# A change to a kernel

A Trainium2 kernel in raw Bass. Each change is traced through the code before it is run; then its result is given, and at the end why.

## The inputs

From the reference program:

~~~python
D_MODEL = 1024
BATCH = 1
SEQ = 512
DEPTH = 1
DEC_BATCH = 8
DEC_SEQ = 4
PAST_LEN = 2048
PAGE_SIZE = 128
HEAD_DIM = 64
HEADS_PER_GROUP = 8
DIL_GROUPS = ((128, 1), (512, 4), (2048, 16))
N_DIL = len(DIL_GROUPS)
N_ATTN_HEADS = N_DIL * HEADS_PER_GROUP
ATTN_WIDTH = N_ATTN_HEADS * HEAD_DIM
ATTN_OUT = HEADS_PER_GROUP * HEAD_DIM
ROT_DIM = HEAD_DIM // 4
ROPE_THETA = 500000.0
QUERY_BLOCK = 128
CONV_WIDTH = D_MODEL
CONV_K = 3
N_EXPERT_GROUPS = 4
EXPERTS_PER_GROUP = 4
TOP_K_IN_GROUP = 2
D_EXPERT = 512
RMS_EPS = 1e-6
IN_COLS = 3 * CONV_WIDTH + 3 * ATTN_WIDTH + 2 * D_MODEL
kernel_name = 'hybrid_conv_dilattn_hmoe_step'
~~~

The reference program's inputs, by name, type and shape:

~~~text
x_prompt: float32 [1, 512, 1024]
x_sample: float32 [8, 4, 1024]
cache_k1: float32 [1, 8, 128, 8, 64]
cache_v1: float32 [1, 8, 128, 8, 64]
cache_k2: float32 [1, 8, 512, 8, 64]
cache_v2: float32 [1, 8, 512, 8, 64]
cache_k3: float32 [1, 8, 2048, 8, 64]
cache_v3: float32 [1, 8, 2048, 8, 64]
state_conv: float32 [1, 8, 2, 1024]
c_prompt: float32 [1, 1024]
c_sample: float32 [8, 1024]
norm1_g: float32 [1, 1024]
norm2_g: float32 [1, 1024]
normf_g: float32 [1024]
w_ada: float32 [1, 1024, 6144]
b_ada: float32 [1, 6144]
w_in: float32 [1, 1024, 9728]
conv_w: float32 [1, 3, 1024]
w_conv_out: float32 [1, 1024, 1024]
w_attn_out: float32 [1, 512, 1024]
w_o: float32 [1, 1024, 1024]
w_rg: float32 [1, 1024, 4]
b_rg: float32 [1, 4]
w_re: float32 [1, 1024, 16]
b_re: float32 [1, 16]
w1: float32 [1, 4, 4, 1024, 512]
w3: float32 [1, 4, 4, 1024, 512]
w2: float32 [1, 4, 4, 512, 1024]
~~~

## The kernel

This version passes the check below. Parts that the changes do not touch are left out, as marked.

~~~python
from contextlib import ExitStack
import concourse.bass as bass
from concourse import mybir
F32 = mybir.dt.float32
F32R = mybir.dt.float32r
BF16 = mybir.dt.bfloat16
U16 = mybir.dt.uint16
I32 = mybir.dt.int32
ALU = mybir.AluOpType
ACT = mybir.ActivationFunctionType
AX = mybir.AxisListType
P = 128
D = 1024
KC = D // P
SEQ = 512
DEC_B, DEC_T = 8, 4
NS = DEC_B * DEC_T
NT = SEQ + NS
HALF = NT // 2
TILES = SEQ // P
HD = 64
HEADS = 8
GROUPS = 3
AC = HEADS * HD // P
WINDOWS = (128, 512, 2048)
SCALE = HD ** -0.5
EPS = 1e-6
NEG = -3.0e38
NE, DE = 16, 512
# ... lines 30 to 41 left out
C_P = 4 * KC
D_P = KC
A0, C0 = B_P, B_P + A_P
D0 = C0 + C_P
N_P = D0 + D_P
RING = 4
# ... lines 48 to 57 stand in the diff
UNITS = TILES
# ... lines 59 to 68 stand in the diff
    prompt_kv = ((k1_p, v1_p), (k2_p, v2_p), (k3_p, v3_p))
# ... lines 70 to 74 left out
    class Region:
        def __init__(self, at):
            self.at = at
        def __call__(self, name, shape, dt=F32):
            n = 2 if dt in (BF16, U16) else 4
            for s in shape[1:]:
                n *= s
            t = nc.alloc_sbuf_tensor_at(name, shape, dt, offset=self.at)
            self.at += -(-n // 32) * 32
            assert self.at <= top, (name, self.at, top)
            return t
    keep = Region(base)
    ident = keep("ident", [P, P])
    small = keep("small", [P, 96])
# ... lines 89 to 95 stand in the diff
    last2 = keep("last2", [P, KC, 2 + 2 * DEC_B])
    stat = keep("stat", [P, 8])
    rstd = keep("rstd", [P, 8])
# ... lines 99 to 101 left out
    adar = Region(yb_at)("adar", [P, RING, 2, BLOCK])
    yb = keep("yb", [P, KC, NT])
    hHi = keep("hHi", [P, KC, NT], F32R)
    hraw = Region(keep.at)("hraw", [P, KC, NT])
    hLo = keep("hLo", [P, KC, NT], F32R)
    wraw = keep("wraw", [P, RING, KC, P])
    whi = keep("whi", [P, RING, KC, P], F32R)
    wlo = keep("wlo", [P, RING, KC, P], F32R)
    c_region = keep.at
    QB = keep("QB", [P, GROUPS, AC, DEC_B, NS])
# ... lines 112 to 139 left out
    nb = r("nb", [P, 2])
# ... lines 141 to 175 left out
    ybHi = Region(toks_at)("ybHi", [P, KC, NT], F32R)
    ybLo = Region(yb_at)("ybLo", [P, KC, NT], F32R)
# ... lines 178 to 189 stand in the diff
    h2_at = r.at
    mixHi = r("mixHi", [P, KC, NT], F32R)
    bcp = r("bcp", [P, KC, P])
    bcs = r("bcs", [P, KC, NS])
    op = r("op", [P, 2, NT])
# ... lines 195 to 232 stand in the diff
    xgT = r("xgT", [P, 2, KC, TS])
# ... lines 234 to 240 left out
    r = Region(h2_at)
    e2Hi = r("e2Hi", [P, FC, D], F32R)
# ... lines 243 to 251 stand in the diff
    yb2 = r("yb2", [P, TILES + 1, D])
    junk3 = r("junk3", [P, D])
    psum = nc.alloc_psum_tensor("psum", [P, 8, 512], F32)
# ... lines 255 to 265 left out
    w1_v = w1[0].rearrange("g e (k p) f -> (g e) p k f", p=P)
    w3_v = w3[0].rearrange("g e (k p) f -> (g e) p k f", p=P)
    w2_v = w2[0].rearrange("g e (k p) f -> (g e) p k f", p=P)
    xp_v = x_prompt[0].rearrange("(n b a) d -> a b n d", b=4, a=TILES)
    yp_v = y_prompt[0].rearrange("(n b a) d -> a b n d", b=4, a=TILES)
    xall_v = x_prompt[0].rearrange("(n b a) d -> b n a d", b=4, a=TILES)
    xs_v = x_sample.rearrange("b q d -> (b q) d")
    ys_v = y_sample.rearrange("b q d -> (b q) d")
    def ada_source(nb, j):
        return wada[:, 2 * j:2 * j + 2, BLOCK * nb:BLOCK * nb + BLOCK]
# ... lines 276 to 294 left out
    SHIFTS = []
# ... lines 296 to 306 left out
        src = caches[0][kv][0, :, DEC_T:].rearrange("b r h d -> b (r h d)")
# ... lines 308 to 348 left out
        c, r_ = divmod(G - SLOTS_B, SLOTS_B)
# ... lines 350 to 353 left out
    with ExitStack() as ctx:
        def sem(name):
            return ctx.enter_context(nc.semaphore(name))
# ... lines 357 to 359 left out
        ada_in = [sem(f"ada_in{k}") for k in range(4)]
# ... lines 361 to 367 left out
        ada_pe = sem("ada_pe")
        ada_ev = sem("ada_ev")
        mrow_done = sem("mrow_done")
        mT_pe = sem("mT_pe")
        sq_done = sem("sq_done")
        ms_done = sem("ms_done")
        sqrt_done = sem("sqrt_done")
# ... lines 375 to 383 left out
        grp = sem("grp")
        bank_free = [sem("bank_free0"), sem("bank_free1")]
# ... lines 386 to 434 left out
        g_lo = sem("g_lo")
        xr_in = sem("xr_in")
        late_in = sem("late_in")
        op_done = sem("op_done")
        opT_pe = sem("opT_pe")
        x2_half = sem("x2_half")
        x2_done = sem("x2_done")
        op_half = sem("op_half")
# ... lines 443 to 455 stand in the diff
        pos_pe = sem("pos_pe")
# ... lines 457 to 462 left out
        e1_in = [sem("e1_in0"), sem("e1_in1")]
        e3_in = [sem("e3_in0"), sem("e3_in1")]
        e2_in = [sem("e2_in0"), sem("e2_in1")]
# ... lines 466 to 505 left out
        def _(sp):
# ... lines 507 to 542 left out
            for m in range(RING, C0):
# ... lines 544 to 546 left out
                if m == RING:
                    sp.wait_ge(ada_pe, len(ADA_FIRST))
# ... lines 549 to 556 stand in the diff
                if m < SHIFTS_AB + RING:
                    dst, src = SHIFTS[m - RING]
                    sp.dma_start(dst, src).then_inc(shift_out, 16)
# ... lines 560 to 583 left out
            with sp.Fori(0, KC - 1) as f:
                for j in range(RING):
                    shift_v3(bass.ds(f, 1), j)
                    sp.wait_ge(lo_done, 4 * f + (C0 + j + 1))
                    src, dst = branch_source(j, bass.ds(f * P + P, P))
                    sp.dma_start(dst, src).then_inc(raw_in[j], 16)
            for m in range(D0, N_P):
# ... lines 591 to 629 stand in the diff
            sp.dma_start(xg[:, 0, :], x_rows[2 * TS:3 * TS, :]).then_inc(xg_in[0], 16)
            with sp.Fori(1, pairs) as jp:
                for q in range(2):
                    e = sp.value_load(tab[0:1, bass.ds(2 * jp + q, 1)], min_val=0, max_val=NE - 1)
                    sp.wait_ge(a_pe, 2 * jp + (q - 1))
                    sp.dma_start(e1[:, q], w1_v[bass.ds(e, 1)].rearrange("e p k f -> (e p) k f")).then_inc(e1_in[q], 16)
# ... lines 636 to 656 left out
        def _(pe):
# ... lines 658 to 666 left out
            def modulation(bank, ring):
                for kk in range(2):
                    for j in range(RING):
                        mm = pe.matmul(psum[NS * j:NS * j + NS, bank, :], cT[:, 2 * j + kk, :], ring[:, j, kk, :],
                                       start=(kk == 0), stop=(kk == 1))
                mm.then_inc(ada_pe, 1)
# ... lines 673 to 698 left out
            for i in range(1, 4):
# ... lines 700 to 712 stand in the diff
                mm.then_inc(grp, 1)
# ... lines 714 to 889 left out
            def mixed_T(f):
                pe.wait_ge(op_done, f + 1)
                if f >= 1:
                    pe.wait_ge(x2_half, f)
                    pe.wait_ge(x2_done, f)
# ... lines 895 to 908 stand in the diff
                    src, rows_n = (bcp, P) if f % 2 else (bcs, NS)
                    for k in range(KC):
# ... lines 911 to 956 stand in the diff
                for s in range(tt + 1):
                    kk = P if s < TILES else NS
                    pe.matmul(psum[0:n, 5, 16 * tt:16 * tt + 16], (ones_b if s < tt else tri_b)[0:kk, 0:n],
                              chosen[0:kk, s, :], start=(s == 0), stop=(s == tt))
            for s in range(TILES + 1):
                kk = P if s < TILES else NS
# ... lines 963 to 976 stand in the diff
            pe.sem_inc(ye_pe, 4)
            pe.sem_inc(xgT_pe, 1)
            def rows_T(slot):
                for k in range(KC):
# ... lines 981 to 987 stand in the diff
                for q in range(2):
# ... lines 989 to 1015 left out
        def _(act):
# ... lines 1017 to 1145 left out
            with act.Fori(0, KC) as f:
                for j in range(RING):
                    split_hi(None, (j + LEAD) % RING, 16 * f + 16 * ((C0 + j + LEAD) // RING + 1), 8 * f + 2 * (C0 + j))
                    for t in range(2):
                        act.wait_ge(grp, 8 * f + (2 * (C0 + j) + t + 1))
# ... lines 1151 to 1153 left out
                            act.wait_ge(g_m1, 2 * f + (t + 3))
# ... lines 1155 to 1180 stand in the diff
            act.activation(rs1[:, 0], rs1[:, 11], ACT.Exp).then_inc(rt_act, 1)
# ... lines 1182 to 1225 left out
        def _(dve):
            local = [0]
            def own(ins):
                local[0] += 1
                ins.then_inc(dve_local, 1)
                dve.wait_ge(dve_local, local[0])
# ... lines 1232 to 1495 left out
            with dve.Fori(0, KC) as f:
                for j in range(RING):
                    split_lo((j + LEAD) % RING, 4 * f + (C0 + j + LEAD + 1))
                    for t in range(2):
# ... lines 1500 to 1502 left out
                        if j == 3:
# ... lines 1504 to 1512 left out
                            dve.tensor_scalar(hi, gmx[:, t, :], 1.0, None, ALU.mult).then_inc(g_hi, 1)
                            dve.wait_ge(g_hi, 2 * f + (t + 1))
                            dve.tensor_tensor(mixLo[:, bass.ds(f, 1), cols].rearrange("p k n -> p (k n)"),
                                              gmx[:, t, :], hi.bitcast(F32), ALU.subtract).then_inc(g_lo, 1)
            own(dve.tensor_scalar(A2[:, :, :], modT[:, 4 * KC:5 * KC, :], 1.0, None, ALU.add))
            own(dve.tensor_tensor(A2[:, :, :], A2[:, :, :], small[:, 56:64].unsqueeze(2).to_broadcast([P, KC, 9]),
# ... lines 1519 to 1525 stand in the diff
                cols = slice(P * f, P * f + P)
                dve.tensor_tensor(x2[:, 0:TILES, cols], psum[:, 2 + f % 2, :].rearrange("p (a n) -> p a n", n=P),
# ... lines 1528 to 1533 stand in the diff
                f = m - D0
# ... lines 1535 to 1537 left out
                for t in range(2):
                    dve.wait_ge(grp, 2 * m + t + 1)
# ... lines 1540 to 1542 left out
                    if t == 1:
                        ins.then_inc(op_half, 1)
                        ins = dve.tensor_tensor(op[:, f % 2, SEQ:NT].rearrange("p (b q) -> p b q", q=DEC_T),
# ... lines 1546 to 1557 stand in the diff
                        dve.tensor_copy(bcp[:, :, :], prm[:, :, 0:1].to_broadcast([P, KC, P])).then_inc(bc_done, 1)
                    else:
# ... lines 1560 to 1606 stand in the diff
            first_best(lg[:, :, 0:4], 0, 3, 2, 3, 4)
# ... lines 1608 to 1618 left out
            for r_ in range(2):
                own(dve.tensor_tensor(onehot[:, r_].rearrange("p t (g e) -> p t g e", g=4),
# ... lines 1621 to 1633 stand in the diff
            own(dve.scalar_tensor_tensor(onehot[:, 3], before, float(TS), ends[:, 5].unsqueeze(1).to_broadcast([P, 5, NE]),
                                         ALU.is_ge, ALU.mult))
            own(dve.tensor_tensor(onehot[:, 3], onehot[:, 3], cst[:, 80:80 + NE].unsqueeze(1).to_broadcast([P, 5, NE]),
# ... lines 1637 to 1646 stand in the diff
            own(dve.tensor_reduce(eidf[:, 0:TABLE], cmpt[:, :, :], AX.X, ALU.add))
# ... lines 1648 to 1653 left out
            own(dve.tensor_reduce(eidf[:, 47:48], eidf[:, 32:32 + more], AX.X, ALU.add))
# ... lines 1655 to 1666 stand in the diff
            dve.wait_ge(rt_act, 2)
# ... lines 1668 to 1674 left out
            def rows_T_copy(slot):
                dve.tensor_copy(xgT[:, slot, 0:4, :].rearrange("p k n -> p (k n)"), psum[:, 0, 0:4 * TS])\
                   .then_inc(xgT_ev, 1)
                dve.tensor_copy(xgT[:, slot, 4:8, :].rearrange("p k n -> p (k n)"), psum[:, 1, 0:4 * TS])\
# ... lines 1679 to 1690 stand in the diff
                        cols = slice(512 * n, 512 * n + 512)
                        dve.wait_ge(hi_done, 4 * jp + (N_P + 2 * q + n + 1))
# ... lines 1693 to 1704 left out
                    dve.tensor_tensor(hidLo[:, q].rearrange("p f n -> p (f n)"), h_q, hi.bitcast(F32),
                                      ALU.subtract).then_inc(g_lo, 1)
                    dve.wait_ge(xgT_pe, 2 * jp + (q + 3))
                    rows_T_copy(1 - q)
# ... lines 1709 to 1715 stand in the diff
                if tt <= TILES:
# ... lines 1717 to 1722 left out
                if tt:
                    dve.wait_ge(f_sq, a + 1)
                    dve.tensor_scalar(stat[0:m, a:a + 1], stat[0:m, a:a + 1], 1.0 / D, EPS, ALU.mult, ALU.add)\
                       .then_inc(ms_done, 1)
# ... lines 1727 to 1733 stand in the diff
        @block.gpsimd
        def _(pool):
            pool.memset(zrow[:, :], 0.0).then_inc(zrow_done, 1)
            pool.wait_ge(ada_pe, len(ADA_FIRST))
# ... lines 1738 to 1793 left out
            for g in range(GROUPS):
                for kv, src in enumerate((kn_rows, vn_rows)):
                    dst = sample_kv[g][kv][0, :, WINDOWS[g] - DEC_T:].rearrange("b q h d -> b (q h d)")
                    pool.dma_start(dst, src[g].rearrange("(b q) n -> b (q n)", q=DEC_T)).then_inc(tail_out, 16)
            pool.wait_ge(lt_ev, 2)
            pool.dma_start(conv_p[0, 0], ltok[0:2, :]).then_inc(conv_out, 16)
            pool.dma_start(conv_s[0].rearrange("b r c -> (b r) c"), ltok[2:18, :]).then_inc(conv_out, 16)
# ... lines 1801 to 1810 stand in the diff
            pairs = pool.value_load(tab[0:1, TABLE:TABLE + 1], min_val=NE // 2, max_val=MAX_PAIRS)
# ... lines 1812 to 1814 left out
            for tt in range(TILES + 1):
                n = P if tt < TILES else NS
                for r_, dst in enumerate((ya, yb2)):
# ... lines 1818 to 1824 stand in the diff
                pool.tensor_tensor(x2[0:n, tt, :], x2[0:n, tt, :], tokt[0:n, 0, :], ALU.mult).then_inc(f_y, 1)
# ... lines 1826 to 1833 left out
def _constants():
# ... lines 1835 to 1868 left out
        own = (new // DEC_T)[None, :] == 4 * half + j[:, None]
# ... lines 1870 to 1876 left out
    small[:, 32:32 + TABLE] = np.arange(TABLE) - NE
# ... lines 1878 to 1889 stand in the diff
    import numpy as _np
# ... lines 1891 to 1904 left out
~~~

## The check

Each version is built for the chip and then run in the instruction-level simulator with its race detector on. The run must end, and the outputs must be finite and agree with the reference within bounds. A version can fail by a data race, a semaphore race, a deadlock, NaN or inf, wrong values, a read of memory that it has not written, or a refusal by the build. The simulator fills memory that was never written with NaN and refuses most reads of bytes that still belong to an earlier tile. The race detector takes semaphore waits and drains, with what follows from them, as order. Queue order serves between TensorE's matmuls and transposes, except in the row-tile case below; on another engine it does not order a compute instruction's write after an earlier compute instruction's read, whatever the distance. It also counts as data races, when nothing orders them, two engines on one PSUM bank and 32-partition quadrant, reads included; two matmuls from different row tiles of one tiling mode into one bank and quadrant; and two Pool instructions in which different Q7 cores both read or both write the same 16 partitions, the cores being counted from each operand's start partition. A wait on an engine's compute instruction covers its earlier compute instructions. Most reads of SBUF or PSUM bytes last written under another tensor's name are refused, padding included.

## Change 1, to the kernel above

~~~diff
--- before.py
+++ after.py
@@ -48,10 +48,8 @@
 LEAD = 3
 BLOCK = 512
 ADA_FIRST = (0, 2, 1, 3)
-ADA_MID = (4, 5, 6, 7, 8, 9)
-ADA_LAST = (10, 11)
-ADA_LEAD = 2
-ADA_AT = {5 * i + 3: nb for i, nb in enumerate(ADA_MID)}
+ADA_MID = (4, 5, 6, 7, 8, 9, 10, 11)
+ADA_AT = {4 * i + 3: nb for i, nb in enumerate(ADA_MID)}
 SLOTS_B = 2 * 9
 UNIT_SLOTS = 4
 DEC_G0 = 2 * 46
@@ -59,10 +57,12 @@
 KEYS_P = SEQ + 2 * P
 KEYS_S = 2 * SEQ + P + GROUPS * NS
 ROT = 8
+XA_AT = {3: (0,), 4: (1,), 5: (2, 3), 6: (4, 5), 7: (6,)}
+XA_BANK = (7, 5, 6, 0, 1, 7, 5, 6)
 def _build(nc, x_prompt, x_sample, cache_k1, cache_v1, cache_k2, cache_v2, cache_k3, cache_v3,
            state_conv, c_prompt, c_sample, norm1_g, norm2_g, normf_g, w_ada, b_ada, w_in, conv_w,
            w_conv_out, w_attn_out, w_o, w_rg, b_rg, w_re, b_re, w1, w3, w2,
-           k_ident, k_tri, k_sel, k_small, k_ropec, k_ropes, k_maskp, k_masks,
+           k_ident, k_tri, k_small, k_ropec, k_ropes, k_maskp, k_masks,
            y_prompt, y_sample, k1_p, v1_p, k2_p, v2_p, k3_p, v3_p, conv_p,
            k1_s, v1_s, k2_s, v2_s, k3_s, v3_s, conv_s):
     caches = ((cache_k1, cache_v1), (cache_k2, cache_v2), (cache_k3, cache_v3))
@@ -89,7 +89,7 @@
     fold = keep("fold", [P, 32])
     cT = keep("cT", [P, KC, 32])
     stT = keep("stT", [P, KC, 2 * DEC_B])
-    modT = keep("modT", [P, 5 * KC, 9])
+    modT = keep("modT", [P, 6 * KC, 9])
     mrow = keep("mrow", [P, BLOCK])
     A1 = keep("A1", [P, KC, 9])
     A2 = keep("A2", [P, KC, 9])
@@ -178,12 +178,13 @@
     r = Region(c_region)
     mixLo = r("mixLo", [P, KC, NT], F32R)
     x2_at = r.at
+    oHi = r("oHi", [P, AC, NT], F32R)
+    oLo = r("oLo", [P, AC, NT], F32R)
+    assert r.at >= x2_at + TILES * D * 4
     gyc = r("gyc", [P, 2, HALF])
     gsg = r("gsg", [P, 2, HALF])
     gm1 = r("gm1", [P, 2, HALF])
     gmx = r("gmx", [P, 2, HALF])
-    oHi = r("oHi", [P, AC, NT], F32R)
-    oLo = r("oLo", [P, AC, NT], F32R)
     r = Region(x2_at)
     x2 = r("x2", [P, TILES + 1, D])
     tokt = r("tokt", [P, 3, D])
@@ -195,38 +196,40 @@
     assert r.at <= toks_at
     r = Region(toks_at)
     toks = r("toks", [NS, 3, D])
-    wr = r("wr", [P, KC, 20])
+    wr = r("wr", [P, KC, 32])
     tri = r("tri", [P, P])
     tri_b = r("tri_b", [P, P], BF16)
     ones_b = r("ones_b", [P, P], BF16)
     br = r("br", [P, 20])
     cst = r("cst", [P, 96])
-    sel = r("sel", [P, P + NS])
     sqp = r("sqp", [P, TILES + 1, KC])
-    sqj_at = r.at
     sqj = r("sqj", [P, TILES + 1, P], BF16)
-    lgT = Region(sqj_at)("lgT", [20, 2, P])
+    slotf = r("slotf", [P, 2, 5])
+    sloti = r("sloti", [P, 2, 5], I32)
+    cw = r("cw", [P, 2, 5])
+    shx = r("shx", [P, P + NS])
+    brb = r("brb", [P, 2, 20])
     r = Region(h2_at)
     h2 = r("h2", [P, TILES + 1, D])
     lg_at = r.at
     lg = r("lg", [P, 5, 20])
-    rt = r("rt", [P, 24, 5, 4])
+    rt = r("rt", [P, 14, 5, 4])
     rs1 = r("rs1", [P, 12, 5])
     onehot = r("onehot", [P, 4, 5, NE])
     chosen = r("chosen", [P, 5, NE], BF16)
     cmp6 = r("cmp6", [P, NE, COUNT_STEPS])
     ends = r("ends", [P, 7, NE])
+    upto = Region(r.at)("upto", [P, NE, NE])
     cmpt = r("cmpt", [1, TABLE, NE])
     eidf = r("eidf", [1, TABLE + 16])
     tab = r("tab", [1, TABLE + 4], I32)
-    slotf = r("slotf", [P, 2, 5])
-    sloti = r("sloti", [P, 2, 5], I32)
-    cw = r("cw", [P, 2, 5])
     assert r.at <= toks_at
     r = Region(oT_at)
-    e1 = r("e1", [P, 2, KC, DE])
-    e3 = r("e3", [P, 2, KC, DE])
+    e13 = r("e13", [P, 2, 2, KC, DE])
+    e1, e3 = e13[:, :, 0], e13[:, :, 1]
     e2_at = r.at
+    xa = Region(e2_at - (TILES + 1) * D * 4)("xa", [P, TILES + 1, D])
+    lgr = Region(e2_at - NT * 4)("lgr", [P, NT])
     e2 = r("e2", [P, 2, FC, D])
     h2T_at = r.at
     xg = r("xg", [TS, 2, D])
@@ -243,9 +246,7 @@
     hidHi = r("hidHi", [P, FC, TS], F32R)
     assert r.at <= lg_at
     r = Region(h2T_at)
-    h2T = r("h2T", [P, 2, KC, P])
-    gate2 = r("gate2", [P, D])
-    adar2 = r("adar2", [P, RING, 2, BLOCK])
+    xaT = r("xaT", [P, KC, NT])
     assert r.at <= x2_at
     r = Region(oT_at)
     ya = r("ya", [P, TILES + 1, D])
@@ -443,13 +444,18 @@
         bc_done = sem("bc_done")
         bcT_pe = sem("bcT_pe")
         bcT_ev = sem("bcT_ev")
+        wr_pad = sem("wr_pad")
         ss2_done = sem("ss2_done")
         h2_done = sem("h2_done")
-        h2T_pe = sem("h2T_pe")
-        h2T_ev = sem("h2T_ev")
+        xa_done = sem("xa_done")
+        xaT_pe = sem("xaT_pe")
+        xaT_act = sem("xaT_act")
+        xaT_dve = sem("xaT_dve")
+        shw_pe = sem("shw_pe")
+        shw_ev = sem("shw_ev")
+        lr_pe = sem("lr_pe")
+        lr_ev = sem("lr_ev")
         lg_pe = sem("lg_pe")
-        lgT_ev = sem("lgT_ev")
-        lgT_pe = sem("lgT_pe")
         rt_dve = sem("rt_dve")
         rt_act = sem("rt_act")
         oh_done = sem("oh_done")
@@ -549,8 +555,9 @@
                     for j in range(RING):
                         sp.dma_start(adar[:, j], ada_source(ADA_MID[0], j)).then_inc(ada_in[0], 16)
                 for j in range(RING):
-                    if ADA_AT.get(m - ADA_LEAD - j, ADA_MID[0]) != ADA_MID[0]:
-                        nb = ADA_AT[m - ADA_LEAD - j]
+                    lead = 3 + (j + 1) // 2
+                    if ADA_AT.get(m - lead, ADA_MID[0]) != ADA_MID[0]:
+                        nb = ADA_AT[m - lead]
                         if j == 0:
                             sp.wait_ge(ada_pe, nb)
                         sp.dma_start(adar[:, j], ada_source(nb, j)).then_inc(ada_in[0], 16)
@@ -591,39 +598,35 @@
                 sp.wait_ge(lo_done, m - RING + 1)
                 sp.dma_start(wraw[:, m % RING], piece_source(m)).then_inc(raw_in[m % RING], 16)
                 if m == D0 + RING - 1:
+                    sp.wait_ge(grp, 2 * (D0 - 1))
+                    for a in (0, 2):
+                        for b in range(4):
+                            sp.dma_start(x2[32 * b:32 * b + 32, a:a + 2, :], xall_v[b][:, a:a + 2, :]).then_inc(xr_in, 16)
+                if m == N_P - 2:
                     sp.wait_ge(grp, 2 * D0)
                     sp.wait_ge(g_lo, 2 * KC)
-                    for a in range(TILES):
-                        for b in range(4):
-                            sp.dma_start(x2[32 * b:32 * b + 32, a, :], xp_v[a, b]).then_inc(xr_in, 16)
                     sp.dma_start(x2[0:NS, TILES, :], xs_v).then_inc(xr_in, 16)
+                    sp.wait_ge(wr_pad, 1)
+                    sp.dma_start(wr[:, :, 0:4], w_rg[0].rearrange("(k p) n -> p k n", p=P)).then_inc(late_in, 16)
+                    sp.dma_start(wr[:, :, 4:20], w_re[0].rearrange("(k p) n -> p k n", p=P)).then_inc(late_in, 16)
             sp.dma_start(tri[:, :], k_tri).then_inc(late_in, 16)
             sp.dma_start(cst[:, :], k_small).then_inc(late_in, 16)
-            sp.dma_start(sel[:, :], k_sel).then_inc(late_in, 16)
-            sp.dma_start(wr[:, :, 0:4], w_rg[0].rearrange("(k p) n -> p k n", p=P)).then_inc(late_in, 16)
-            sp.dma_start(wr[:, :, 4:20], w_re[0].rearrange("(k p) n -> p k n", p=P)).then_inc(late_in, 16)
             sp.dma_start(br[:, 0:4], b_rg.to_broadcast([P, 4])).then_inc(late_in, 16)
             sp.dma_start(br[:, 4:20], b_re.to_broadcast([P, 16])).then_inc(late_in, 16)
             sp.dma_start(e1[:, 0], w1_v[0]).then_inc(e1_in[0], 16)
             sp.dma_start(e3[:, 0], w3_v[0]).then_inc(e3_in[0], 16)
-            sp.dma_start(e1[:, 1], w1_v[1]).then_inc(e1_in[1], 16)
             for j in range(RING):
                 shift_v3(slice(KC - 1, KC), j)
             sp.wait_ge(grp, 2 * N_P)
-            sp.dma_start(gate2[0:NS, :], b_ada[0:1, 5 * D:6 * D].to_broadcast([NS, D])).then_inc(late_in, 16)
-            for j in range(RING):
-                sp.dma_start(adar2[:, j], ada_source(ADA_LAST[0], j)).then_inc(ada_in[0], 16)
             sp.dma_start(e2[:, 0], w2_v[0]).then_inc(e2_in[0], 16)
+            sp.dma_start(e2[:, 1], w2_v[1]).then_inc(e2_in[1], 16)
+            sp.wait_ge(h2_done, TILES + 1)
+            sp.dma_start(e1[:, 1], w1_v[1]).then_inc(e1_in[1], 16)
             sp.dma_start(e3[:, 1], w3_v[1]).then_inc(e3_in[1], 16)
-            sp.dma_start(e2[:, 1], w2_v[1]).then_inc(e2_in[1], 16)
-            sp.wait_ge(ada_pe, ADA_LAST[0] + 1)
-            for j in range(RING):
-                sp.dma_start(adar2[:, j], ada_source(ADA_LAST[1], j)).then_inc(ada_in[0], 16)
+            sp.dma_start(tokt[:, 0, :], normf_g.rearrange("(a n) -> a n", a=1).to_broadcast([P, D])).then_inc(late_in, 16)
             sp.wait_ge(disp_out, 160)
             sp.dma_start(xg[:, 0, :], x_rows[0:TS, :]).then_inc(xg_in[0], 16)
             sp.dma_start(xg[:, 1, :], x_rows[TS:2 * TS, :]).then_inc(xg_in[1], 16)
-            sp.wait_ge(h2_done, TILES + 1)
-            sp.dma_start(tokt[:, 0, :], normf_g.rearrange("(a n) -> a n", a=1).to_broadcast([P, D])).then_inc(late_in, 16)
             sp.wait_ge(tab_done, 1)
             pairs = sp.value_load(tab[0:1, TABLE:TABLE + 1], min_val=NE // 2, max_val=MAX_PAIRS)
             sp.wait_ge(xgT_pe, 2)
@@ -700,13 +703,15 @@
                 first_modulation(i)
             pe.wait_ge(xT_ev[0], TILES + 1)
             pe.wait_ge(xT_ev[1], TILES + 1)
-            def project(m, slot, xhi, xlo, t, k_n=KC, free=None, fresh=False):
+            def project(m, slot, xhi, xlo, t, k_n=KC, free=None, fresh=False, mixed=False):
                 if free is not None:
                     pe.wait_ge(bank_free[t], free)
                 cols = slice(HALF * t, HALF * t + HALF)
                 for k in range(k_n):
                     if fresh:
                         pe.wait_ge(hlo_done, k + 1)
+                    if mixed:
+                        pe.wait_ge(g_lo, 2 * k + t + 1)
                     for n, (w, x) in enumerate(((whi, xhi), (wlo, xhi), (whi, xlo))):
                         mm = pe.matmul(psum[:, t, 0:HALF], w[:, slot, k, :], x[:, k, cols],
                                        start=(k == 0 and n == 0), stop=(k == k_n - 1 and n == 2))
@@ -895,14 +900,24 @@
                 for a in range(TILES):
                     pe.transpose(psum[:, 2 + f % 2, P * a:P * a + P], op[:, f % 2, P * a:P * a + P], ident[:, :])
                 pe.transpose(psum[0:NS, 4, 0:P], op[:, f % 2, SEQ:NT], ident[:, :]).then_inc(opT_pe, 1)
+            def rows_shift(f):
+                if f == 5:
+                    pe.wait_ge(late_in, 96)
+                    for kk in range(2):
+                        for j in range(RING):
+                            mm = pe.matmul(psum[NS * j:NS * j + NS, 7, 0:9], wr[:, 4 * kk + j, :],
+                                           modT[:, 3 * KC + 4 * kk + j, :], start=(kk == 0), stop=(kk == 1))
+                    mm.then_inc(shw_pe, 1)
+                if f == 6:
+                    pe.wait_ge(shw_ev, 2)
+                    pe.matmul(psum[:, 7, 32:52], shx[:, 0:P], fold[:, 0:20], start=True, stop=True)
+                    pe.matmul(psum[0:NS, 7, 64:84], shx[:, P:P + NS], fold[:, 0:20], start=True, stop=True)\
+                        .then_inc(shw_pe, 1)
             for m in range(D0, N_P):
                 pe.wait_ge(lo_done, m + 1)
-                if m == D0:
-                    pe.wait_ge(g_lo, 2 * KC)
-                for t in range(2):
-                    project(m, m % RING, mixHi, mixLo, t, free=m)
                 f = m - D0
-                if 1 <= f < 5:
+                project(m, m % RING, mixHi, mixLo, 0, free=m, mixed=(m == D0))
+                if 1 <= f < 7:
                     pe.wait_ge(bc_done, f)
                     if f >= 2:
                         pe.wait_ge(bcT_ev, f - 1)
@@ -911,46 +926,54 @@
                         mm = pe.transpose(psum[0:rows_n, 5 + k // 4, P * (k % 4):P * (k % 4) + P], src[:, k, :],
                                           ident[:, :])
                     mm.then_inc(bcT_pe, 1)
+                rows_shift(f)
                 if f >= 1:
                     mixed_T(f - 1)
+                project(m, m % RING, mixHi, mixLo, 1, free=m, mixed=(m == D0))
+            def channels_T(k):
+                pe.wait_ge(xa_done, k + 1)
+                bank = XA_BANK[k]
+                if k == 0:
+                    pe.wait_ge(shw_ev, 4)
+                elif k < 3:
+                    pe.wait_ge(bcT_ev, 6)
+                elif k < 5:
+                    pe.wait_ge(bank_free[bank], N_P)
+                else:
+                    pe.wait_ge(xaT_act, k - 4)
+                for a in range(TILES):
+                    mm = pe.transpose(psum[:, bank, P * a:P * a + P], xa[:, a, P * k:P * k + P], ident[:, :])
+                mm.then_inc(xaT_pe, 1)
+            channels_T(0)
+            channels_T(1)
             mixed_T(KC - 1)
-            def router(tt):
-                n = P if tt < TILES else NS
-                pe.wait_ge(h2T_ev, tt + 1)
-                if tt >= 2:
-                    pe.wait_ge(lgT_ev, tt - 1)
-                for k in range(KC):
-                    mm = pe.matmul(psum[0:20, 5 + tt % 2, 0:n], wr[:, k, :], h2T[:, tt % 2, k, 0:n],
-                                   start=(k == 0), stop=(k == KC - 1))
-                mm.then_inc(lg_pe, 1)
-            def router_T(tt):
-                n = P if tt < TILES else NS
-                pe.wait_ge(lgT_ev, tt + 1)
-                pe.transpose(psum[0:n, 4, 32 * tt:32 * tt + 20], lgT[:, tt % 2, 0:n], ident[0:20, 0:20])\
-                    .then_inc(lgT_pe, 1)
+            for k in range(2, KC):
+                channels_T(k)
             pe.wait_ge(x2_half, KC)
             pe.wait_ge(x2_done, KC)
-            pe.wait_ge(late_in, 128)
+            for k in range(KC):
+                mm = pe.transpose(psum[:, 4, NS * k:NS * k + NS], xa[0:NS, TILES, P * k:P * k + P], ident[0:NS, 0:NS])
+            mm.then_inc(xaT_pe, 1)
+            def router(kk, bank, at, cols):
+                for j in range(RING):
+                    k = 4 * kk + j
+                    mm = pe.matmul(psum[NS * j:NS * j + NS, bank, at:at + cols.stop - cols.start], wr[:, k, :],
+                                   xaT[:, k, cols], start=(kk == 0), stop=(kk == 1))
+                return mm
+            pe.wait_ge(xaT_act, 4)
+            router(0, 3, 0, slice(0, SEQ))
+            pe.wait_ge(xaT_act, 6)
+            pe.wait_ge(xaT_dve, 2)
+            router(1, 3, 0, slice(0, SEQ)).then_inc(lr_pe, 1)
+            pe.wait_ge(xaT_dve, 3)
+            router(0, 4, 256, slice(SEQ, NT))
+            router(1, 4, 256, slice(SEQ, NT)).then_inc(lr_pe, 1)
             for tt in range(TILES + 1):
                 n = P if tt < TILES else NS
-                pe.wait_ge(h2_done, tt + 1)
-                if tt >= 2:
-                    pe.wait_ge(h2T_ev, tt - 1)
-                for k in range(KC):
-                    mm = pe.transpose(psum[:, 2 * (tt % 2) + k // 4, P * (k % 4):P * (k % 4) + n],
-                                      h2[0:n, tt, P * k:P * k + P], ident[0:n, 0:n])
-                mm.then_inc(h2T_pe, 1)
-                if tt >= 1:
-                    router(tt - 1)
-                if tt >= 2:
-                    router_T(tt - 2)
-            router(TILES)
-            router_T(TILES - 1)
-            router_T(TILES)
-            def last_gate_rows(nb):
-                pe.wait_ge(ada_in[0], 64 * (nb - 2))
-                modulation(2 + nb - ADA_LAST[0], adar2)
-            last_gate_rows(ADA_LAST[0])
+                pe.wait_ge(lr_ev, 1 if tt < TILES else 2)
+                mm = pe.matmul(psum[0:n, 2, 32 * tt:32 * tt + 20], lgr[:, P * tt:P * tt + n], fold[:, 0:20],
+                               start=True, stop=True)
+            mm.then_inc(lg_pe, 1)
             pe.wait_ge(oh_done, 1)
             for tt in range(TILES + 1):
                 n = P if tt < TILES else NS
@@ -963,14 +986,6 @@
                 mm = pe.matmul(psum[:, 6, 0:16], ones_b[0:kk, :], chosen[0:kk, s, :],
                                start=(s == 0), stop=(s == TILES))
             mm.then_inc(pos_pe, 1)
-            last_gate_rows(ADA_LAST[1])
-            pe.wait_ge(mrow_done, len(ADA_FIRST) + 3)
-            def last_gate():
-                for banks, cols, rows_n in (((6, 7), slice(0, P), P), ((3, 5), slice(P, P + NS), NS)):
-                    for n in range(2):
-                        mm = pe.matmul(psum[0:rows_n, banks[n], :], sel[:, cols], gate2[:, 512 * n:512 * n + 512],
-                                       start=True, stop=True)
-                    mm.then_inc(bcT_pe, 1)
             pe.wait_ge(tab_done, 1)
             pairs = pe.value_load(tab[0:1, TABLE:TABLE + 1], min_val=NE // 2, max_val=MAX_PAIRS)
             pe.sem_inc(ab_pe, 2)
@@ -981,7 +996,6 @@
                     mm = pe.transpose(psum[:, k // 4, TS * (k % 4):TS * (k % 4) + TS],
                                       xg[:, slot, P * k:P * k + P], ident[0:TS, 0:TS])
                 mm.then_inc(xgT_pe, 1)
-            last_gate()
             pe.wait_ge(xg_in[0], 16)
             rows_T(0)
             with pe.Fori(0, pairs) as jp:
@@ -1155,26 +1169,33 @@
                         act.activation((gsg if j % 2 else gyc)[:, t, :], psum[:, t, 0:HALF],
                                        ACT.Sigmoid if j % 2 else ACT.Copy).then_inc(bank_free[t], 1)
             split_hi_at(D0 + LEAD)
+            def channels(k):
+                act.wait_ge(xaT_pe, k + 1)
+                act.activation(xaT[:, k, 0:SEQ], psum[:, XA_BANK[k], :], ACT.Copy).then_inc(xaT_act, 1)
             for f in range(KC):
                 if D0 + LEAD + 1 + f < N_P:
                     split_hi_at(D0 + LEAD + 1 + f)
+                if f == KC - 1:
+                    act.activation(rstd[:, TILES + 1:8], stat[:, TILES + 1:8], ACT.Sqrt).then_inc(sqrt_done, 1)
+                    for k in range(4):
+                        channels(k)
                 act.wait_ge(x2_half, f + 1)
                 act.wait_ge(x2_done, f + 1)
                 if f:
                     act.wait_ge(ss2_done, (TILES + 1) * f)
-                for tt in range(TILES + 1):
+                for tt in range(TILES + 1 if f < KC - 1 else 3):
                     n = P if tt < TILES else NS
                     act.activation(sqj[0:n, tt, :], x2[0:n, tt, P * f:P * f + P], ACT.Square,
                                    accum_out=sqp[0:n, tt, f:f + 1]).then_inc(ss2_done, 1)
+            channels(5)
+            channels(7)
             act.wait_ge(ms_done, 2)
+            act.wait_ge(sqrt_done, 2)
             act.activation(rstd[:, :], stat[:, :], ACT.Sqrt).then_inc(sqrt_done, 1)
-            for tt in range(TILES + 1):
-                n = P if tt < TILES else NS
-                act.wait_ge(h2T_pe, tt + 1)
-                if tt >= 2:
-                    act.wait_ge(lg_pe, tt - 1)
-                src = psum[:, 2 * (tt % 2):2 * (tt % 2) + 2, :].rearrange("p b (k n) -> p (b k) n", n=P)
-                act.activation(h2T[:, tt % 2, :, 0:n], src[:, :, 0:n], ACT.Copy).then_inc(h2T_ev, 1)
+            act.wait_ge(lr_pe, 1)
+            act.activation(lgr[:, 0:SEQ], psum[:, 3, :], ACT.Copy).then_inc(lr_ev, 1)
+            act.wait_ge(lr_pe, 2)
+            act.activation(lgr[:, SEQ:NT], psum[:, 4, 256:256 + NS], ACT.Copy).then_inc(lr_ev, 1)
             act.wait_ge(rt_dve, 1)
             act.activation(rt[:, 1], rt[:, 0], ACT.Exp).then_inc(rt_act, 1)
             act.wait_ge(rt_dve, 2)
@@ -1519,7 +1540,7 @@
                                   ALU.mult))
             def residual(f):
                 if f == 0:
-                    dve.wait_ge(xr_in, 16 * (4 * TILES + 1))
+                    dve.wait_ge(xr_in, 16 * 9)
                 dve.wait_ge(opT_pe, f + 1)
                 if f == 0:
                     own(dve.memset(sqp[:, :, :], 1.0))
@@ -1528,6 +1549,14 @@
                                   x2[:, 0:TILES, cols], ALU.add).then_inc(x2_half, 1)
                 dve.tensor_tensor(x2[0:NS, TILES, cols], psum[0:NS, 4, 0:P], x2[0:NS, TILES, cols], ALU.add)\
                    .then_inc(x2_done, 1)
+            def scaled(f):
+                cols = slice(P * f, P * f + P)
+                dve.wait_ge(x2_half, f + 1)
+                dve.wait_ge(x2_done, f + 1)
+                dve.tensor_tensor(xa[:, 0:TILES, cols], x2[:, 0:TILES, cols],
+                                  tokt[:, 0, cols].unsqueeze(1).to_broadcast([P, TILES, P]), ALU.mult)
+                dve.tensor_tensor(xa[0:NS, TILES, cols], x2[0:NS, TILES, cols], toks[:, 0, cols], ALU.mult)\
+                   .then_inc(xa_done, 1)
             for m in range(D0, N_P):
                 if m + LEAD < N_P:
                     split_lo((m + LEAD) % RING, m + LEAD + 1)
@@ -1546,12 +1575,19 @@
                                                 psum[:, t, n:HALF].rearrange("p (b q) -> p b q", q=DEC_T),
                                                 gate[:, 1:9].unsqueeze(2).to_broadcast([P, DEC_B, DEC_T]), ALU.mult)
                     ins.then_inc(bank_free[t], 1)
+                    if t == 0:
+                        if f == 0:
+                            dve.memset(wr[:, :, 20:32], 0.0).then_inc(wr_pad, 1)
+                        if f >= 1:
+                            residual(f - 1)
+                        for n in XA_AT.get(f, ()):
+                            scaled(n)
                 dve.wait_ge(bank_free[0], m + 1)
                 dve.wait_ge(bank_free[1], m + 1)
                 dve.wait_ge(op_half, f + 1)
                 dve.sem_inc(op_done, 1)
-                if f < 4:
-                    prm = (A2[:, :, :], modT[:, 3 * KC:4 * KC, :])[f // 2]
+                if f < 6:
+                    prm = (A2[:, :, :], modT[:, 3 * KC:4 * KC, :], modT[:, 5 * KC:6 * KC, :])[f // 2]
                     if f >= 2:
                         dve.wait_ge(bcT_pe, f - 1)
                     if f % 2 == 0:
@@ -1560,47 +1596,64 @@
                         dve.tensor_copy(bcs[:, :, :].rearrange("p k (b q) -> p k b q", q=DEC_T),
                                         prm[:, :, 1:9].unsqueeze(3).to_broadcast([P, KC, DEC_B, DEC_T]))\
                            .then_inc(bc_done, 1)
-                if 1 <= f < 5:
+                if 1 <= f < 7:
                     dve.wait_ge(bcT_pe, f)
                     rows_n = P if f % 2 else NS
                     dve.tensor_copy((tokt if f % 2 else toks)[:, (f - 1) // 2, :],
                                     psum[0:rows_n, 5:7, :].rearrange("p b n -> p (b n)")).then_inc(bcT_ev, 1)
-                if f >= 1:
-                    residual(f - 1)
+                    dve.wait_ge(bcT_ev, f)
+                if f == 5:
+                    dve.wait_ge(shw_pe, 1)
+                    dve.tensor_copy(shx[:, 0:P], psum[:, 7, 0:1].to_broadcast([P, P])).then_inc(shw_ev, 1)
+                    dve.tensor_copy(shx[:, P:P + NS].rearrange("p (b q) -> p b q", q=DEC_T),
+                                    psum[:, 7, 1:9].unsqueeze(2).to_broadcast([P, DEC_B, DEC_T])).then_inc(shw_ev, 1)
+                if f == 6:
+                    dve.wait_ge(late_in, 96)
+                    dve.wait_ge(shw_pe, 2)
+                    dve.tensor_tensor(brb[:, 0], psum[:, 7, 32:52], br[:, :], ALU.add).then_inc(shw_ev, 1)
+                    dve.tensor_tensor(brb[0:NS, 1], psum[0:NS, 7, 64:84], br[0:NS, :], ALU.add).then_inc(shw_ev, 1)
             residual(KC - 1)
+            scaled(KC - 1)
+            for n, k in enumerate((4, 6)):
+                dve.wait_ge(xaT_pe, k + 1)
+                dve.tensor_copy(xaT[:, k, 0:SEQ], psum[:, XA_BANK[k], :]).then_inc(xaT_dve, 1)
+            dve.wait_ge(xaT_pe, KC + 1)
+            dve.tensor_copy(xaT[:, :, SEQ:NT], psum[:, 4, 0:NS * KC].rearrange("p (k n) -> p k n", n=NS))\
+               .then_inc(xaT_dve, 1)
+            dve.wait_ge(ss2_done, (TILES + 1) * (KC - 1) + 3)
+            last = slice(P * (KC - 1), P * KC)
+            for tt in range(3, TILES + 1):
+                n = P if tt < TILES else NS
+                own(dve.tensor_tensor_reduce(out=sqj[0:n, tt, :], in0=x2[0:n, tt, last], in1=x2[0:n, tt, last], scale=1.0,
+                                             scalar=0.0, op0=ALU.mult, op1=ALU.add, accum_out=sqp[0:n, tt, KC - 1:KC]))
+            own(dve.tensor_reduce(stat[:, 0:TILES + 1], sqp[:, :, :], AX.X, ALU.add))
+            dve.tensor_scalar(stat[:, :], stat[:, :], 1.0 / D, EPS, ALU.mult, ALU.add).then_inc(ms_done, 1)
             own(dve.memset(ones_b[:, :], 1.0))
             own(dve.memset(lg[:, :, :], 0.0))
-            dve.wait_ge(late_in, 128)
             own(dve.tensor_copy(tri_b[:, :], tri[:, :]))
-            dve.wait_ge(ss2_done, (TILES + 1) * KC)
-            own(dve.tensor_reduce(stat[:, 0:TILES + 1], sqp[:, :, :], AX.X, ALU.add))
-            dve.tensor_scalar(stat[:, :], stat[:, :], 1.0 / D, EPS, ALU.mult, ALU.add).then_inc(ms_done, 1)
-            dve.wait_ge(sqrt_done, 2)
+            own(dve.tensor_tensor(upto[:, :, :], cst[:, 80:80 + NE].unsqueeze(2).to_broadcast([P, NE, NE]),
+                                  cst[:, 80:80 + NE].unsqueeze(1).to_broadcast([P, NE, NE]), ALU.is_ge))
+            dve.wait_ge(sqrt_done, 3)
             own(dve.reciprocal(rstd[:, :], rstd[:, :]))
-            for tt in range(TILES + 1):
+            def normed(tt):
                 n = P if tt < TILES else NS
-                tab_ = tokt if tt < TILES else toks
-                own(dve.scalar_tensor_tensor(h2[0:n, tt, :], x2[0:n, tt, :], rstd[0:n, tt:tt + 1], tab_[0:n, 0, :],
-                                             ALU.mult, ALU.mult))
-                dve.tensor_tensor(h2[0:n, tt, :], h2[0:n, tt, :], tab_[0:n, 1, :], ALU.add).then_inc(h2_done, 1)
-            for tt in range(TILES + 1):
-                n = P if tt < TILES else NS
-                dve.wait_ge(lg_pe, tt + 1)
-                if tt >= 2:
-                    dve.wait_ge(lgT_pe, tt - 1)
-                dve.tensor_copy(lgT[:, tt % 2, 0:n], psum[0:20, 5 + tt % 2, 0:n]).then_inc(lgT_ev, 1)
-            dve.wait_ge(lgT_pe, TILES + 1)
+                dve.scalar_tensor_tensor(h2[0:n, tt, :], xa[0:n, tt, :], rstd[0:n, tt:tt + 1],
+                                         (tokt if tt < TILES else toks)[0:n, 1, :], ALU.mult, ALU.add).then_inc(h2_done, 1)
+            normed(0)
+            dve.wait_ge(lg_pe, 1)
             own(dve.tensor_tensor(lg[:, 0:TILES, :],
-                                  psum[:, 4, 0:32 * TILES].rearrange("p (t n) -> p t n", n=32)[:, :, 0:20],
-                                  br[:, :].unsqueeze(1).to_broadcast([P, TILES, 20]), ALU.add))
-            own(dve.tensor_tensor(lg[0:NS, TILES, :], psum[0:NS, 4, 32 * TILES:32 * TILES + 20], br[0:NS, :], ALU.add))
+                                  psum[:, 2, 0:32 * TILES].rearrange("p (t n) -> p t n", n=32)[:, :, 0:20],
+                                  rstd[:, 0:TILES].unsqueeze(2).to_broadcast([P, TILES, 20]), ALU.mult))
+            own(dve.tensor_tensor(lg[:, 0:TILES, :], lg[:, 0:TILES, :],
+                                  brb[:, 0].unsqueeze(1).to_broadcast([P, TILES, 20]), ALU.add))
+            own(dve.scalar_tensor_tensor(lg[0:NS, TILES, :], psum[0:NS, 2, 32 * TILES:32 * TILES + 20],
+                                         rstd[0:NS, TILES:TILES + 1], brb[0:NS, 1], ALU.mult, ALU.add))
             tok4 = [P, 5, 4]
             rev = cst[:, 0:4].unsqueeze(1).to_broadcast(tok4)
             def first_best(values, diff, best, mark, pick, key):
                 own(dve.tensor_reduce(rs1[:, best], values, AX.X, ALU.max))
                 own(dve.tensor_tensor(rt[:, diff], values, rs1[:, best].unsqueeze(2).to_broadcast(tok4), ALU.subtract))
-                own(dve.tensor_scalar(rt[:, mark], rt[:, diff], 0.0, None, ALU.is_equal))
-                own(dve.tensor_tensor(rt[:, mark], rt[:, mark], rev, ALU.mult))
+                own(dve.scalar_tensor_tensor(rt[:, mark], rt[:, diff], 0.0, rev, ALU.is_equal, ALU.mult))
                 own(dve.tensor_reduce(rs1[:, key], rt[:, mark], AX.X, ALU.max))
                 own(dve.tensor_tensor(rt[:, pick], rt[:, mark], rs1[:, key].unsqueeze(2).to_broadcast(tok4),
                                       ALU.is_equal))
@@ -1621,13 +1674,14 @@
                                       rt[:, 3].unsqueeze(3).to_broadcast(tok16),
                                       rt[:, 8 if r_ == 0 else 13].unsqueeze(2).to_broadcast(tok16), ALU.mult))
             dve.tensor_tensor(chosen[:, :, :], onehot[:, 0], onehot[:, 1], ALU.add).then_inc(oh_done, 1)
+            normed(1)
             dve.wait_ge(pos_pe, 1)
             own(dve.tensor_tensor(cmp6[:, :, :], psum[:, 6, 0:16].unsqueeze(2).to_broadcast([P, NE, COUNT_STEPS]),
                                   cst[:, 8:8 + COUNT_STEPS].unsqueeze(1).to_broadcast([P, NE, COUNT_STEPS]), ALU.is_gt))
             own(dve.tensor_reduce(ends[:, 0], cmp6[:, :, :], AX.X, ALU.add))
-            for n, sh in enumerate((1, 2, 4, 8)):
-                own(dve.tensor_copy(ends[:, n + 1, 0:sh], ends[:, n, 0:sh]))
-                own(dve.tensor_tensor(ends[:, n + 1, sh:NE], ends[:, n, sh:NE], ends[:, n, 0:NE - sh], ALU.add))
+            own(dve.tensor_tensor(upto[:, :, :], upto[:, :, :], ends[:, 0].unsqueeze(1).to_broadcast([P, NE, NE]),
+                                  ALU.mult))
+            own(dve.tensor_reduce(ends[:, 4], upto[:, :, :], AX.X, ALU.add))
             own(dve.tensor_tensor(ends[:, 5], ends[:, 4], ends[:, 0], ALU.subtract))
             own(dve.tensor_tensor(ends[:, 5], ends[:, 5], cst[:, 64:64 + NE], ALU.add))
             before = psum[:, 5, 0:80].rearrange("p (t n) -> p t n", n=16)
@@ -1637,10 +1691,12 @@
                                   ALU.add))
             own(dve.scalar_tensor_tensor(onehot[:, 3], onehot[:, 3], float(TS), before, ALU.mult, ALU.add))
             for r_ in range(2):
-                own(dve.tensor_tensor(onehot[:, 2], onehot[:, r_], onehot[:, 3], ALU.mult))
-                own(dve.tensor_reduce(slotf[:, r_], onehot[:, 2], AX.X, ALU.add))
-                own(dve.tensor_copy(sloti[:, r_], slotf[:, r_]))
+                own(dve.tensor_tensor(onehot[:, r_], onehot[:, r_], onehot[:, 3], ALU.mult))
+            own(dve.tensor_reduce(slotf[:, :, :], onehot[:, 0:2], AX.X, ALU.add))
+            own(dve.tensor_copy(sloti[:, :, :], slotf[:, :, :]))
             dve.sem_inc(slot_done, 1)
+            for tt in range(2, TILES + 1):
+                normed(tt)
             shape = [1, TABLE, NE]
             own(dve.tensor_tensor(cmpt[:, :, :], ends[0:1, 4].unsqueeze(1).to_broadcast(shape),
                                   cst[0:1, 32:32 + TABLE].unsqueeze(2).to_broadcast(shape), ALU.is_le))
@@ -1655,12 +1711,6 @@
             own(dve.tensor_scalar(eidf[:, 47:48], eidf[:, 47:48], float(NE // 2), None, ALU.add))
             own(dve.tensor_copy(tab[:, TABLE:TABLE + 1], eidf[:, 47:48]))
             dve.sem_inc(tab_done, 1)
-            dve.wait_ge(ada_pe, 12)
-            dve.wait_ge(late_in, 128)
-            rows4 = psum[:, 2:4, :].rearrange("p b n -> p (b n)")
-            dve.tensor_tensor(gate2[0:NS, :], rows4[0:NS, :], gate2[0:NS, :], ALU.add).then_inc(mrow_done, 1)
-            dve.tensor_copy(gate2[NS:2 * NS, :], rows4[NS:2 * NS, :]).then_inc(mrow_done, 1)
-            dve.tensor_copy(gate2[2 * NS:P, :], rows4[2 * NS:P, :]).then_inc(mrow_done, 1)
             dve.wait_ge(rt_act, 1)
             own(dve.tensor_reduce(rs1[:, 5], rt[:, 1], AX.X, ALU.add))
             own(dve.reciprocal(rs1[:, 6], rs1[:, 5]))
@@ -1679,12 +1729,7 @@
                    .then_inc(xgT_ev, 1)
             dve.wait_ge(xgT_pe, 2)
             rows_T_copy(0)
-            dve.wait_ge(bcT_pe, 5)
-            dve.tensor_copy(tokt[:, 2, :], psum[:, 6:8, :].rearrange("p b n -> p (b n)")).then_inc(bcT_ev, 1)
-            dve.wait_ge(bcT_pe, 6)
-            for n, bank in enumerate((3, 5)):
-                dve.tensor_copy(toks[:, 2, 512 * n:512 * n + 512], psum[0:NS, bank, :]).then_inc(bcT_ev, 1)
-            dve.wait_ge(bcT_ev, 7)
+            dve.wait_ge(bcT_ev, 6)
             with dve.Fori(0, pairs) as jp:
                 for q in range(2):
                     for n in range(2):
@@ -1709,7 +1754,7 @@
                     dve.wait_ge(ye_pe, 4 * jp + (2 * q + 6))
                     dve.wait_ge(ye_out[q], 16 * jp + 16)
                     dve.tensor_copy(yev[:, q, 512:1024], psum[0:TS, 7, :]).then_inc(ye_ev1, 1)
-            dve.wait_ge(late_in, 144)
+            dve.wait_ge(late_in, 112)
             for tt in range(TILES + 2):
                 a = tt - 1
                 m = P if a < TILES else NS
@@ -1727,7 +1772,7 @@
                 if tt <= TILES:
                     own(dve.tensor_tensor(ya[0:n, tt], ya[0:n, tt], tab_[0:n, 2, :], ALU.mult))
                 if tt:
-                    dve.wait_ge(sqrt_done, a + 3)
+                    dve.wait_ge(sqrt_done, a + 4)
                     dve.reciprocal(rstd[0:m, a:a + 1], rstd[0:m, a:a + 1]).then_inc(rec_done, 1)
                 if tt <= TILES:
                     dve.tensor_tensor(x2[0:n, tt, :], x2[0:n, tt, :], ya[0:n, tt], ALU.add).then_inc(f_mix, 1)
@@ -1801,10 +1846,10 @@
             pool.wait_ge(conv_out, 32)
             pool.wait_ge(xz_out, 16 * ZERO_N)
             pool.wait_ge(slot_done, 1)
-            pool.wait_ge(h2_done, TILES + 1)
             for r_ in range(2):
                 for tt in range(TILES + 1):
                     n = P if tt < TILES else NS
+                    pool.wait_ge(h2_done, tt + 1)
                     pool.indirect_dma_start(x_rows, bass.IndirectOffsetOnAxis(sloti[0:n, r_, tt:tt + 1], 0),
                                             h2[0:n, tt, :], None).then_inc(disp_out, 16)
             pool.wait_ge(tab_done, 1)
@@ -1818,7 +1863,7 @@
                     pool.indirect_dma_start(dst[0:n, tt], None, y_rows,
                                             bass.IndirectOffsetOnAxis(sloti[0:n, r_, tt:tt + 1], 0))\
                         .then_inc(yg_in[tt], 16)
-            pool.wait_ge(late_in, 144)
+            pool.wait_ge(late_in, 112)
             for tt in range(TILES + 1):
                 n = P if tt < TILES else NS
                 pool.wait_ge(xn_done, TILES + 2 + tt)
@@ -1878,12 +1923,8 @@
     small[:, 64:64 + NE] = NE - 1 - np.arange(NE)
     small[:, 80:80 + NE] = np.arange(NE)
     bf = lambda a: (np.ascontiguousarray(a).view(np.uint32) >> 16).astype(np.uint16)
-    sel = np.zeros((P, P + NS), np.float32)
-    for j in range(RING):
-        sel[NS * j, 0:P] = 1
-        sel[NS * j + 1 + np.arange(NS) // DEC_T, P + np.arange(NS)] = 1
     return {
-        "k_ident": np.eye(P, dtype=np.float32), "k_tri": np.triu(np.ones((P, P), np.float32), 1), "k_sel": sel,
+        "k_ident": np.eye(P, dtype=np.float32), "k_tri": np.triu(np.ones((P, P), np.float32), 1),
         "k_small": small, "k_ropec": ropec, "k_ropes": ropes, "k_maskp": bf(maskp), "k_masks": bf(masks),
     }
 def kernel(**inputs):
~~~

### Trace

Step 1. The hunks in order.
- Constants: ADA_LAST joins ADA_MID, key spacing falls from 5 to 4; XA_AT and XA_BANK added; `k_sel` dropped.
- modT grows to 6*KC rows.
- oHi/oLo move ahead of gyc; `wr` widens to 32; slotf, sloti, cw move; shx, brb, upto added; lgT and sel removed.
- e1/e3 become slices of `e13`; `xa` and `lgr` are placed below `e2_at`; xaT replaces h2T, gate2, adar2.
- Semaphores wr_pad, xa_done, xaT_*, shw_*, lr_* added; h2T_*, lgT_* removed.
- SP: ada leads, x2 loads in 8+1 transfers, late_in totals 96 and 112, expert loads reordered.
- PE: `mixed` waits, six broadcasts, rows_shift on bank 7, channels_T, router in column tiles, lgr folded by `fold`.
- ACT: channels, an early Sqrt, lgr copies.
- DVE: scaled, brb, normed from xa, upto, slot sums.
- Pool: h2_done waited per tile; late_in 112.

Step 2. Ada loads. `lead = 3 + (j + 1) // 2` gives 3, 4, 4, 5. For nb=5 (key 7), j=0 issues at m=10 after `ada_pe >= 5`, and j=3 at m=12. The final key is 4*7+3 = 31, with loads at m=34 to 36. The old j=3 offset was also 5. modT rows for nb=11 would be 44 to 47, inside 48. The modulation, bias and transposing lines that consume ADA_AT are left out.

Step 3. x2 loads. Does `sp.wait_ge(grp, 2 * (D0 - 1))` free oHi/oLo? That count covers every piece but the last of C. The last C piece is j=3, handled by ACT as a Sigmoid gate; that oHi is not its operand is likely, though branch_source and the choice of operand are left out. Bytes: oHi and oLo take 2*8704 = 17408, and x2 tiles 0 to 3 take 16384, so gyc (from 17408) is untouched. Tile 4 (16384 to 20480) overlaps gyc and gsg, and is loaded only after `grp 2*D0` and `g_lo 2*KC`. Eight loads plus one give the 16*9 that residual(0) waits for. No cycle appears: at m=N_P-2 SP needs lo_done N_P-5, reached before D begins, and wr_pad comes at f=0.

Step 4. Broadcasts. bc_done rises at f=0..5 and PE consumes at f=1..6. tokt 0, toks 0, tokt 1, toks 1, tokt 2, toks 2 are filled in that order, so bcT_ev ends at 6, the value waited later. At f=2 DVE rewrites bcp after `bcT_pe >= 1`. These counts agree.

Step 5. rows_shift. late_in sums wr 2 + tri + cst + br 2 = 6, so 96 is exact; normf, the seventh, is issued only after `h2_done` 5. The wr columns 20:32 are zeroed by the memset before SP's wr loads. The four outputs at partitions 32j lie in different quadrants of bank 7, as column tiles; the Trainium skill's PSUM page treats groups in different quadrants of one bank as independent. The later products at columns 32 and 64 only clear bits, and nothing accumulates on them afterwards. DVE copies bank 7 after shw_pe 1, and PE writes again after shw_ev 2.

Step 6. channels_T banks are 7, 5, 6, 0, 1, 7, 5, 6. k=0 waits shw_ev 4; k=1,2 wait bcT_ev 6; k=3,4 wait bank_free N_P; k=5,6,7 wait xaT_act 1, 2, 3, which are ACT's copies of channels 0, 1, 2. ACT takes 0 to 3, 5, 7 (six counts), DVE takes 4, 6 and the sample tile (three). The router's waits 4, 6/2 and 3 match. Bank 3 is free after x2_done KC; bank 4 column 256 is written after xaT_dve 3. Banks 5 and 6 for the position sums follow those same waits.

Step 7. Square sums: ACT gives 35 + 3 = 38 counts at ss2_done, and DVE waits exactly 38 before taking tiles 3 and 4. The early Sqrt reads stat[:, 5:8] before those three increments, so DVE's later write of stat is ordered behind it. sqrt_done becomes 3, and the tail's `a + 4` follows.

Step 8. xa placement. `xa = Region(e2_at - (TILES + 1) * D * 4)` occupies e2_at-20480 up to e2_at. Tile tt begins at e2_at-20480+4096*tt, so tile 4 is e2_at-4096 to e2_at. What occupied those bytes before f=3 depends on oT_at, whose line is left out. The `e1` and `e3` loads into slot 1 wait for h2_done 5, so they do not cut into xa early.

Step 9. lgr placement. `lgr = Region(e2_at - NT * 4)("lgr", [P, NT])` spans 544*4 = 2176 bytes, from e2_at-2176 to e2_at. That lies inside xa tile 4, at offset 4096-2176 = 1920 bytes, i.e. columns 480 to 1023. Is tile 4 still needed when lgr is written? Its writer is `dve.tensor_tensor(xa[0:NS, TILES, cols], ...)`, partitions 0 to 31. PE's transposes of it finish before lr_pe, so that reader is safe. The other reader is normed: `dve.scalar_tensor_tensor(h2[0:n, tt, :], xa[0:n, tt, :], ...)`, and for tt=4 it reads xa[0:32, 4, 0:1024].

Step 10. Order of the two. ACT writes `lgr[:, 0:SEQ]` over all 128 partitions after lr_pe 1, then `lgr[:, SEQ:NT]` after lr_pe 2. PE's folding matmuls wait lr_ev 1 and 2, then raise lg_pe. DVE runs normed(0), waits `lg_pe` 1, routes, runs normed(1), waits pos_pe, and only then reaches `for tt in range(2, TILES + 1): normed(tt)`. So normed(4) always follows both lgr writes, and partitions 0 to 31, columns 480 to 1023 hold raw router sums last written as lgr. No line rewrites xa in between: scaled(7) precedes the xaT tile-4 transposes. normed(0) to normed(3) use tiles ending at e2_at-4096, clear of lgr.

Step 11. Is it a race instead? ACT's write follows DVE's xa write and PE's read through xa_done, xaT_pe and lr_pe; normed(4) follows lr_ev through lg_pe. All ordered, so the race detector has nothing here. The read is of bytes last written under another tensor's name, which the check refuses.

Step 12. Remaining places. upto aliases cmpt, but its last read (the ends[:, 4] reduction) precedes the cmpt write through own. Pool's per-tile h2_done wait matches normed's increments. tokt[:, 0] is overwritten after h2_done 5, past every scaled read. xaT is written only after PE has issued all of D and raised xaT_pe.

Step 13. Weighing. The semaphore counts and banks agree where the lines are printed; the hidden oT_at and ada lines leave some doubt about an earlier race. The certain fault on every schedule is normed(4) reading xa tile 4 under lgr. The forecast is a refused read of another tensor's data in the sample tile, ahead of any comparison of values.

Verdict before the run: it reads memory that it has not written, or goes out of bounds (chance of passing: 4 in 100).

### Result

The version read memory that it had not written, or went out of bounds.

~~~text
RuntimeError: Attempt to read data for sbuf tensor xa_159 (id: 116) accessed memory that's potentially conflicting with
  - lgr_160 (line 82, 
~~~

## Trying a fix

Steps 9, 10 and 11 found this. The message, cut after line 82, names `xa_159` as the tensor read and `lgr_160` as the conflicting name: normed(4). `lgr` needs 2176 bytes dead from lr_pe 1 until lg_pe 1; xaT channel 0 is exactly that.

~~~diff
--- before.py
+++ after.py
@@ -230,5 +230,4 @@
     e2_at = r.at
     xa = Region(e2_at - (TILES + 1) * D * 4)("xa", [P, TILES + 1, D])
-    lgr = Region(e2_at - NT * 4)("lgr", [P, NT])
     e2 = r("e2", [P, 2, FC, D])
     h2T_at = r.at
@@ -248,4 +247,5 @@
     r = Region(h2T_at)
     xaT = r("xaT", [P, KC, NT])
+    lgr = xaT[:, 0]
     assert r.at <= x2_at
     r = Region(oT_at)
~~~

xa tile 4 keeps its own data until normed(4). ACT's first copy replaces `xaT[:, 0, 0:SEQ]` after lr_pe 1, when only sample columns are still to be read; the second waits for lr_pe 2. The xg loads over those bytes come after lg_pe through oh_done, slot_done and disp_out. No space is added. The remaining risk is a later fault hidden by the refused read, or one in left-out lines. Chance of passing: 85 in 100.

The patched version passed the check.

The run passed, so the refused read is gone and no hidden fault showed; it was not run on a chip. The patch cures the fault and gives up no overlap. "2176 bytes dead from lr_pe 1" is too wide: the last 128 bytes, `xaT[:, 0, SEQ:NT]`, are read until lr_pe 2, which the second copy awaits. Since `lgr` now carries xaT's name, only order protects it. The printed code shows no other place to mend.

## Why change 1 failed

The rule comes from the check text: most reads of SBUF or PSUM bytes last written under another tensor's name are refused. Before the change neither `xa` nor `lgr` existed: `h2` was built from `x2`, and the logits passed through `lgT`, which shared `sqj`'s bytes at `sqj_at`.

A chip would be harmed (not run): by the code's order, columns 480 to 1023 of `h2` for the sample rows would be built from raw router sums.

The trace in hindsight. The forecast was right, by the real cause. Steps 9 and 10 decided it, and they hold: 4096-2176 = 1920 bytes, 1920/4 = column 480, and `normed(4)` placed after `lg_pe`. Recounted, the other numbers hold too: 38 at `ss2_done`, 96 and 112 at `late_in`, six and three at the `xaT` counters, N_P-5 = D0+3.

Step 3 guessed that the last C piece does not read `oHi`, and step 8 left open what held `xa`'s bytes before, since `oT_at` is not printed. The patched version keeps both placements and passed, so neither doubt was a fault under the check.

To carry over. When a change places buffers by address arithmetic, add up their spans and, where two overlap, find the last reader of the one written first; here a late normalisation read came after the transposes that seemed to be its final use.
